# A change to a kernel

A Trainium2 kernel in Tile. Each change is traced through the code before it is run; then its result is given, and at the end why.

## The inputs

From the reference program:

~~~python
D_MODEL = 1024
BATCH = 1
SEQ = 512
DEPTH = 1
CHUNK = 64
Q_BLOCK = 128
D_FF = 2816
FFN_RES_WEIGHT = 0.5
ADA_SUBLAYERS = 3
ADA_WIDTH = ADA_SUBLAYERS * 3 * D_MODEL
MLA_HEADS = 8
MLA_Q_RANK = 256
MLA_KV_RANK = 128
MLA_NOPE = 64
MLA_ROPE = 32
MLA_V = 64
ROPE_THETA = 10000.0
CA_HEADS = 8
CA_HEAD_DIM = 64
CA_LEFT_CHUNKS = 8
CA_BAND = CA_LEFT_CHUNKS + 1
MAX_REL_DIST = 256
CA_WIDTH = CA_HEADS * CA_HEAD_DIM
MLA_OUT_WIDTH = MLA_HEADS * MLA_V
W_IN_COLS = MLA_Q_RANK + MLA_KV_RANK + MLA_ROPE + 3 * CA_WIDTH + 2 * D_MODEL
EPS = 1e-6
NEG_INF = -1e30
kernel_name = "hybrid_mla_chunkattn_macaron_adaln"
_drawn_inputs = setup_inputs
def setup_inputs(seed: int = 0) -> dict:
    key = jax.random.key(seed)
    ks = jax.random.split(key, 24)
    L, D = DEPTH, D_MODEL
    def w(k, shape, fan_in, mult=1.0):
        return jax.random.normal(k, shape, jnp.float32) * (mult * fan_in ** -0.5)
    def gain(k, shape):
        return 1.0 + 0.1 * jax.random.normal(k, shape, jnp.float32)
    offsets = jax.random.randint(ks[2], (BATCH, 1), 0, 64, dtype=jnp.int32) * CHUNK
    positions = offsets + jnp.arange(SEQ, dtype=jnp.int32)[None, :]
    return {
        "x": jax.random.normal(ks[0], (BATCH, SEQ, D), jnp.float32),
        "c": jax.random.normal(ks[1], (BATCH, D), jnp.float32),
        "positions": positions,
        "w_ada": w(ks[3], (L, D, ADA_WIDTH), D),
        "b_ada": 0.1 * jax.random.normal(ks[4], (L, ADA_WIDTH), jnp.float32),
        "ffn1_norm": gain(ks[5], (L, D)),
        "ffn1_w_in": w(ks[6], (L, D, 2 * D_FF), D),
        "ffn1_w_out": w(ks[7], (L, D_FF, D), D_FF),
        "mix_norm": gain(ks[8], (L, D)),
        "w_in": w(ks[9], (L, D, W_IN_COLS), D),
        "mla_q_norm": gain(ks[10], (L, MLA_Q_RANK)),
        "mla_w_uq": w(ks[11], (L, MLA_Q_RANK, MLA_HEADS * (MLA_NOPE + MLA_ROPE)), MLA_Q_RANK),
        "mla_kv_norm": gain(ks[12], (L, MLA_KV_RANK)),
        "mla_w_ukv": w(ks[13], (L, MLA_KV_RANK, MLA_HEADS * (MLA_NOPE + MLA_V)), MLA_KV_RANK),
        "rel_bias": 0.5 * jax.random.normal(ks[14], (L, 2 * MAX_REL_DIST + 1, CA_HEADS), jnp.float32),
        "w_branch_a": w(ks[15], (L, MLA_OUT_WIDTH, D), MLA_OUT_WIDTH),
        "w_branch_b": w(ks[16], (L, CA_WIDTH, D), CA_WIDTH),
        "w_out": w(ks[17], (L, D, D), D),
        "ffn2_norm": gain(ks[18], (L, D)),
        "ffn2_w_in": w(ks[19], (L, D, 2 * D_FF), D),
        "ffn2_w_out": w(ks[20], (L, D_FF, D), D_FF),
        "final_norm": gain(ks[21], (D,)),
    }
def setup_inputs(seed=0):
    import zlib
    import numpy as np
    out = dict(_drawn_inputs(seed))
    spreads = {}
    factors = {'mix_norm': 2.803, 'mla_q_norm': 8.0, 'mla_kv_norm': 3.27}
    for name, (base, spread) in spreads.items():
        noise = np.random.default_rng([zlib.crc32(name.encode()), seed]).standard_normal(out[name].shape)
        drawn = base * np.exp(spread * noise) if base else spread * noise
        out[name] = __import__('jax').numpy.asarray(drawn.astype(out[name].dtype))
    for name, factor in factors.items():
        out[name] = (out[name] * factor).astype(out[name].dtype)
    return out
~~~

## The kernel

This version passes the check below. Parts that the changes do not touch are left out, as marked.

~~~python
import math
from contextlib import ExitStack
import numpy as np
import concourse.bass as bass
import concourse.tile as tile
from concourse import mybir
from concourse.masks import make_identity
F32 = mybir.dt.float32
F32R = mybir.dt.float32r
I32 = mybir.dt.int32
AF = mybir.ActivationFunctionType
ALU = mybir.AluOpType
AX = mybir.AxisListType
PSUM = bass.MemoryType.PSUM
P = 128
S = 512
D = 1024
NT = S // P
KT = D // P
FF = 2816
NF = FF // P
F0 = 3
HEADS = 8
NOPE, ROPE = 64, 32
QD = NOPE + ROPE
HROPE = ROPE // 2
LAT = 256 + 128 + 32
EPS = 1e-6
BIG = 1e30
MLA_SCALE = QD ** -0.5
CA_SCALE = 64 ** -0.5
COL_FFN1, COL_MIX, COL_FFN2, COL_Q, COL_KV, COL_C = 0, 8, 16, 24, 26, 27
COL_B = 35
EARLY = 2
GA = 5
MLA_PLAN = "f2 t0 f2 t1 s0 s1 f1 v0 s2 f1 t2 v1 f2 s3 t3 f1 v2 f1 v3"
TURN_PLAN = "f2 t0 f2 t1 s0 s1 f2 v0 s2 f2 t2 v1 f2 s3 t3 f2 v2 f2 v3"
CA_PLAN = "f2 t0 f2 t1 s0 s1 f2 s2 f2 v0 t2 f2 v1 s3 t3 f2 v2 f1 v3"
END_PLAN = "f3 t0 f2 t1 s0 s1 f2 v0 s2 f2 t2 v1 f2 s3 t3 f2 v2 f0 v3"
NCOL = COL_B + 72
def split_bits(value, bits, parts):
    out = []
    for _ in range(parts - 1):
        _, e = math.frexp(value)
        q = 2.0 ** (e - bits)
        piece = math.floor(value / q) * q
        out.append(piece)
        value -= piece
    out.append(float(np.float32(value)))
    return out
class Head:
    def __init__(self, blk, h, scores, mask, v, out):
        self.blk, self.nc, self.h, self.scores_into, self.mask, self.out = blk, blk.nc, h, scores, mask, out
        self.probs = blk.sc4((P, 10 * P))
        self.st = blk.stat()
        self.v = v
        self.offs = [P * (qi * (qi + 1) // 2) for qi in range(NT)]
        self.pts = {}
    def scores(self, qi):
        nc = self.nc
        n, o = (qi + 1) * P, self.offs[qi]
        s = self.blk.bank("s")
        self.scores_into(s, qi, n)
        p = self.probs[:, o:o + n]
        low, tot, inv = (self.st[:, 4 * qi + i:4 * qi + i + 1] for i in range(3))
        nc.vector.tensor_tensor_reduce(
            p, s[:, :n], self.mask[:, (NT - 1 - qi) * P:], 1.0, 3.0e38, ALU.add, ALU.min, low)
        nc.scalar.activation(p, p, AF.Exp, scale=-1.0, bias=low, accum_out=tot)
        nc.vector.reciprocal(inv, tot)
        nc.vector.tensor_scalar(p, p, inv, None, op0=ALU.mult)
    def turn(self, kb):
        nc = self.nc
        n = (NT - kb) * P
        pt = self.blk.bank("t")
        for i, qi in enumerate(range(kb, NT)):
            o = self.offs[qi] + kb * P
            nc.tensor.transpose(pt[:, i * P:(i + 1) * P], self.probs[:, o:o + P], self.blk.ident)
        pair = self.blk.slot([P, 2, 512], F32R, "pt")
        ph, pl = pair[:, 0], pair[:, 1]
        nc.scalar.copy(ph[:, :n], pt[:, :n])
        nc.vector.tensor_tensor(pl[:, :n], pt[:, :n], ph[:, :n].bitcast(F32), op=ALU.subtract)
        self.pts[kb] = ph, pl
    def values(self, kb):
        mm = self.nc.tensor.matmul
        if kb == 0:
            self.vs = self.blk.v_parts(self.v, self.h)
            self.o = self.blk.bank("o")
        n = (NT - kb) * P
        for i, part in enumerate(self.pts[kb]):
            mm(self.o[:, kb * P:], self.vs[:, kb], part[:, :n], start=kb == 0 and i == 0, stop=kb == NT - 1 and i == 1)
    def finish(self):
        nc, blk, h = self.nc, self.blk, self.h
        o32, b = blk.o32[:, h // 2 % 2], (h % 2) * 64
        main, rest = slice(b, b + 64), slice(64 - b, 128 - b)
        nc.scalar.copy(o32[main], self.o[rest])
        nc.vector.tensor_tensor(o32[main], self.o[main], o32[main], op=ALU.add)
        if h % 2:
            self.out.append(blk.slot([P, 2, S], F32R, "o_hl"))
            blk.split(o32, self.out[-1][:, 0], self.out[-1][:, 1])
class Fill:
    def __init__(self, ahead):
        self.jobs, self.ready, self.run, self.ahead = [], [], None, ahead
    def add(self, prepare, run):
        self.jobs.append((prepare, run))
    def look(self, n):
        while self.jobs and len(self.ready) < n:
            prepare, run = self.jobs.pop(0)
            self.ready.append((run, prepare()))
# ... lines 109 to 122 left out
    def drain(self):
        self(1 << 30)
class Block:
    def __init__(self, tc, io, ctx):
        self.tc, self.nc, self.io = tc, tc.nc, io
        nc = self.nc
        self.fix = ctx.enter_context(tc.tile_pool(name="fix", bufs=1))
        self.ring = ctx.enter_context(tc.tile_pool(name="ring", bufs=3))
        self.main = ctx.enter_context(tc.tile_pool(name="main", bufs=NF))
        self.ps = ctx.enter_context(tc.tile_pool(name="ps", bufs=2, space=PSUM))
        fix = self.fix
        self.x = fix.tile([P, NT, D], F32, tag="x16", name="x_sb")
        dram = ctx.enter_context(tc.tile_pool(name="dram", bufs=1, space=bass.MemoryType.DRAM))
        self.x_home = [dram.tile([P, D], F32, name=f"x_home{t}") for t in range(NT)]
        self.hH = fix.tile([P, KT, S], F32R, name="h_hi")
        self.hL = fix.tile([P, KT, S], F32R, name="h_lo")
        self.ident = fix.tile([P, P], F32, name="ident")
        self.ones = fix.tile([P, P], F32R, name="ones")
        self.cols = fix.tile([P, NCOL], F32, name="cols_sb")
        self.cact = fix.tile([P, KT], F32, name="cact")
        self.neghalf = fix.tile([P, 4], F32, name="neghalf")
        self.scale = [fix.tile([P, KT], F32, name=f"scale{i}") for i in range(3)]
        self.shift = [fix.tile([P, KT], F32, name=f"shift{i}") for i in range(3)]
        self.cos = fix.tile([P, NT, HROPE], F32, name="cos_sb")
        self.sin = fix.tile([P, NT, HROPE], F32, name="sin_sb")
        self.ss = fix.tile([P, NT, 2], F32, name="ss")
        self.rstd = fix.tile([P, NT], F32, name="rstd")
# ... lines 150 to 152 left out
    def bank(self, tag):
        return self.ps.tile([P, 512], F32, tag=tag, name="ps_" + tag, bufs={"mm": 3, "o": 1}.get(tag, 2))
    def slot(self, shape, dtype, name):
        return self.main.tile(list(shape), dtype, tag="slot", name=name, bufs=NF)
    def sc4(self, shape=(P, D), dtype=F32):
        return self.ring.tile(list(shape), dtype, tag="sc4", name="sc4")
    def raw(self, n, src):
        t = self.ring.tile([P, n], F32, tag="raw", name="raw", bufs=4)
        self.nc.sync.dma_start(t, src)
        return t
    def split(self, src, hi, lo, low_engine=None):
        nc = self.nc
        nc.scalar.copy(hi, src)
        (low_engine or nc.vector).tensor_tensor(lo, src, hi.bitcast(F32), op=ALU.subtract)
    def unit(self, n, src, low_engine=None, store=None):
        raw = self.raw(n, src)
        if store:
            hi, lo = (store([P, n], F32R, "w" + p) for p in "hl")
        else:
            hi = self.ring.tile([P, n], F32R, tag="wh", name="wh")
            lo = self.ring.tile([P, n], F32R, tag="wl", name="wl")
        self.split(raw, hi, lo, low_engine or self.low_engine)
        return hi, lo
    def mm3(self, ps, lhs, rhs, start, stop):
        (lh, ll), (rh, rl) = lhs, rhs
        mm = self.nc.tensor.matmul
        mm(ps, lh, rh, start=start, stop=False)
        mm(ps, lh, rl, start=False, stop=False)
        mm(ps, ll, rh, start=False, stop=stop)
    def rsqrt(self, out, mean):
        nc = self.nc
        n = mean.shape[-1]
        nc.gpsimd.tensor_tensor(out, mean, self.neghalf[:, :n], op=ALU.pow)
    def square_half(self, t, hf, junk):
        self.nc.scalar.activation(
            junk, self.x[:, t, hf * 512:(hf + 1) * 512], AF.Square,
            scale=1.0 / 32.0, accum_out=self.ss[:, t, hf:hf + 1])
    def token_rstd(self, t):
        nc = self.nc
        nc.vector.tensor_scalar(self.ss[:, t, 0:1], self.ss[:, t, 0:1], EPS, None, op0=ALU.add)
        nc.vector.tensor_tensor(self.ss[:, t, 0:1], self.ss[:, t, 0:1], self.ss[:, t, 1:2], op=ALU.add)
        self.rsqrt(self.rstd[:, t:t + 1], self.ss[:, t, 0:1])
    def norm_token(self, t, which, xn):
        nc = self.nc
        nc.vector.tensor_scalar(xn, self.x[:, t], self.rstd[:, t:t + 1], None, op0=ALU.mult)
        h32 = xn.rearrange("p (k c) -> p k c", k=KT)
        for g in range(2):
            pt = self.bank("t")
            for j in range(4):
                nc.tensor.transpose(pt[:, j * P:(j + 1) * P], xn[:, (4 * g + j) * P:(4 * g + j + 1) * P], self.ident)
            for j in range(4):
                k = 4 * g + j
                sc, sh = self.scale[which][:, k:k + 1], self.shift[which][:, k:k + 1]
                if j == 0:
                    nc.vector.tensor_scalar(h32[:, k], pt[:, j * P:(j + 1) * P], sc, sh, op0=ALU.mult, op1=ALU.add)
                else:
                    nc.scalar.activation(h32[:, k], pt[:, j * P:(j + 1) * P], AF.Identity, scale=sc, bias=sh)
        ts = slice(t * P, (t + 1) * P)
        self.split(h32, self.hH[:, :, ts], self.hL[:, :, ts])
    def ada_step(self, acc, j, w, first=False):
        if first:
            self.nc.vector.tensor_scalar(acc, w, self.cact[:, j:j + 1], None, op0=ALU.mult)
        else:
            self.nc.vector.scalar_tensor_tensor(acc, w, self.cact[:, j:j + 1], acc, op0=ALU.mult, op1=ALU.add)
    def ada_columns(self, acc, vec):
        nc = self.nc
        res = self.ring.tile([P, KT], F32, tag="adac", name="adac", bufs=2)
        for g in range(0, KT, 4):
            pt = self.bank("t")
            for j in range(4):
                nc.tensor.transpose(pt[:, j * P:(j + 1) * P], acc[:, (g + j) * P:(g + j + 1) * P], self.ident)
            nc.vector.tensor_reduce(res[:, g:g + 4], pt.rearrange("p (j c) -> p j c", j=4), axis=AX.X, op=ALU.add)
        b = COL_B + KT * vec
        nc.vector.tensor_tensor(res, res, self.cols[:, b:b + KT], op=ALU.add)
        return res
    def ada_rows(self, acc, out):
        nc = self.nc
        hi, lo = self.sc4(dtype=F32R), self.sc4(dtype=F32R)
        self.split(acc, hi, lo)
        for hf in range(2):
            cs = slice(hf * 512, (hf + 1) * 512)
            ps = self.bank("t")
            nc.tensor.matmul(ps, self.ones, hi[:, cs], start=True, stop=False)
            nc.tensor.matmul(ps, self.ones, lo[:, cs], start=False, stop=True)
            nc.scalar.mul(out[:, cs], ps, 0.5)
    def ada_vector(self, vec):
        io, nc = self.io, self.nc
        layer, kind = divmod(vec, 3)
        acc = self.main.tile([P, D], F32, tag="ada", name="ada_acc", bufs=1)
        if kind == 2:
            nc.gpsimd.memset(acc, 0.0)
            nc.scalar.dma_start(acc[0:1], io["b_ada"][:, vec * D:(vec + 1) * D])
        for j in range(KT):
            self.ada_step(acc, j, self.raw(D, io["w_ada"][j * P:(j + 1) * P, vec * D:(vec + 1) * D]), j == 0 and kind < 2)
            yield
        if kind == 2:
            self.gate[layer] = self.fix.tile([P, D], F32, tag="gate", name="gate_bc", bufs=2)
            self.ada_rows(acc, self.gate[layer])
        else:
            res = self.ada_columns(acc, vec)
            if kind == 0:
                nc.vector.tensor_copy(self.shift[layer], res)
            else:
                col = (COL_FFN1, COL_MIX, COL_FFN2)[layer]
                nc.vector.scalar_tensor_tensor(
                    self.scale[layer], res, 1.0, self.cols[:, col:col + KT], op0=ALU.add, op1=ALU.mult)
        yield
    def vectors(self, vecs):
        for vec in vecs:
            yield from self.ada_vector(vec)
    @staticmethod
    def advance(gen, n):
        for _ in range(n):
            next(gen, None)
    def rope_angles(self):
        nc, io = self.nc, self.io
        n = NT * HROPE
        work = self.sc4((P, 4, n))
        pos_i = self.ring.tile([P, NT], I32, tag="posi", name="pos_i", bufs=1)
        freq, pos = work[:, 3, :HROPE], work[:, 3, HROPE:HROPE + NT]
        nc.scalar.dma_start(pos_i, io["pos"])
        nc.scalar.dma_start(freq, io["freq"])
        nc.vector.tensor_copy(pos, pos_i)
        ang, q, r = (work[:, i] for i in range(3))
        for t in range(NT):
            nc.vector.tensor_scalar(ang[:, t * HROPE:(t + 1) * HROPE], freq, pos[:, t:t + 1], None, op0=ALU.mult)
        magic = 1.5 * 2.0 ** 23
        nc.vector.tensor_scalar(q, ang, 1.0 / (2.0 * math.pi), magic, op0=ALU.mult, op1=ALU.add)
        nc.vector.tensor_scalar(q, q, magic, None, op0=ALU.subtract)
        big = magic * 2.0 ** 11
        nc.vector.tensor_scalar(r, q, big, big, op0=ALU.add, op1=ALU.subtract)
        nc.vector.tensor_tensor(q, q, r, op=ALU.subtract)
        for piece in split_bits(2.0 * math.pi, 12, 4):
            for part in (r, q):
                nc.vector.scalar_tensor_tensor(ang, part, -piece, ang, op0=ALU.mult, op1=ALU.add)
        lim = 3.1415925
        nc.vector.tensor_scalar(ang, ang, lim, -lim, op0=ALU.min, op1=ALU.max)
        sin = self.sin.rearrange("p t f -> p (t f)")
        cos = self.cos.rearrange("p t f -> p (t f)")
        nc.scalar.activation(sin, ang, AF.Sin)
        nc.scalar.activation(q, ang, AF.Sin, scale=0.5)
        nc.vector.tensor_tensor(q, q, q, op=ALU.mult)
        nc.vector.tensor_scalar(cos, q, -2.0, 1.0, op0=ALU.mult, op1=ALU.add)
    def start(self):
        nc, io = self.nc, self.io
        nc.scalar.dma_start(self.cols, io["cols"])
        engines = {getattr(mybir.EngineType, e) for e in ("PE", "SP", "DVE", "Activation", "Pool")}
        with self.tc.manual_schedule(engines=engines):
            return self.first_units()
    def first_units(self):
        nc, io = self.nc, self.io
        ones = self.ones.bitcast(F32)[:, 0:1]
        gain, bsc = self.cols[:, COL_FFN1:COL_FFN1 + KT], self.cols[:, COL_B + KT:COL_B + 2 * KT]
        base = self.ring.tile([P, KT], F32, tag="adac", name="base", bufs=2)
        banks = [self.bank(tag) for tag in ("mm", "mm", "mm", "o", "s", "s")]
        turned = [self.slot([P, 2, S], F32, "xn_t") for _ in range(KT // 2)]
        xns = [self.slot([P, D], F32, "xn0") for _ in range(NT)]
        accs, raws, units, pts, pas = {}, {}, {}, {}, {}
        def load_ada(k):
            parts = []
            for g in range(2):
                parts.append(self.slot([P, D], F32, "w_first"))
                nc.sync.dma_start(parts[-1], io["w_first"][k, g])
            accs[k] = self.slot([P, 2 * P], F32, "ada0"), parts
        def load_w(k):
            raws[k] = self.raw(2 * F0 * P, io["w1_first"][k])
        def split_w(k):
            hi = self.ring.tile([P, 2 * F0 * P], F32R, tag="wh", name="wh")
            lo = self.ring.tile([P, 2 * F0 * P], F32R, tag="wl", name="wl")
            self.split(raws.pop(k), hi, lo, nc.gpsimd)
            units[k] = hi, lo
        def steps(k, js):
            if k < KT:
                acc, parts = accs[k]
                for j in js:
                    self.ada_step(acc, j, parts[j // 4][:, j % 4 * 2 * P:(j % 4 + 1) * 2 * P], j == 0)
        def turn(k, ts=range(NT)):
            if k not in pts:
                pts[k] = self.bank("t")
            for t in ts:
                nc.tensor.transpose(pts[k][:, t * P:(t + 1) * P], xns[t][:, k * P:(k + 1) * P], self.ident)
        def keep(k):
            nc.scalar.copy(turned[k // 2][:, k % 2], pts.pop(k))
        def gather(k):
            acc, _ = accs.pop(k)
            pas[k] = self.bank("t")
            for i in range(2):
                nc.tensor.matmul(pas[k][:, i:i + 1], acc[:, i * P:(i + 1) * P], ones, start=True, stop=True)
        def vectors(k):
            pa = pas.pop(k)
            sh, sc = self.shift[0][:, k:k + 1], self.scale[0][:, k:k + 1]
            nc.vector.tensor_scalar(sh, pa[:, 0:1], self.cols[:, COL_B + k:COL_B + k + 1], None, op0=ALU.add)
            nc.vector.tensor_scalar(sc, pa[:, 1:2], gain[:, k:k + 1], base[:, k:k + 1], op0=ALU.mult, op1=ALU.add)
            return sc, sh
        def modulate(k, src, sc, sh, between=None):
            h32 = self.sc4((P, S)) if k < KT - 1 else self.main.tile([P, S], F32, tag="ada", name="h32", bufs=1)
            nc.scalar.activation(h32, src, AF.Identity, scale=sc, bias=sh)
            if between:
                between()
            self.split(h32, self.hH[:, k], self.hL[:, k])
        def mms(k, group):
            (hi, lo), (h, l) = units[k], (self.hH[:, k], self.hL[:, k])
            for n, (left, right) in enumerate(((hi, h), (hi, l), (lo, h))):
                for i in group:
                    nc.tensor.matmul(banks[i], left[:, i * P:(i + 1) * P], right,
                                     start=k == 0 and n == 0, stop=k == KT - 1 and n == 2)
        def square(t):
            nc.scalar.activation(xns[t], self.x[:, t], AF.Square, scale=1.0 / 32.0, accum_out=self.ss[:, t, 0:1])
        def rstd(t):
            nc.vector.tensor_scalar(self.ss[:, t, 1:2], self.ss[:, t, 0:1], EPS, None, op0=ALU.add)
            self.rsqrt(self.rstd[:, t:t + 1], self.ss[:, t, 1:2])
        def normed(t):
            nc.vector.tensor_scalar(xns[t], self.x[:, t], self.rstd[:, t:t + 1], None, op0=ALU.mult)
        load_ada(0)
        for t in range(NT):
# ... lines 368 to 391 left out
        turn(0, (2, 3))
        modulate(0, pts.pop(0), sc, sh, lambda: steps(1, range(4)))
        split_w(0)
        turn(1, (2, 3))
# ... lines 396 to 402 left out
        for k in range(KT):
# ... lines 404 to 406 left out
            pairs = [((k + 2, j + 4), (k + 3, j)) for j in range(4)]
            def ahead(js):
                for j in js:
                    for kk, jj in pairs[j]:
                        steps(kk, (jj,))
            early = EARLY if k else 3
            mms(k, range(early))
            if k < KT - 1:
                gather(k + 1)
                sc, sh = vectors(k + 1)
                modulate(k + 1, turned[(k + 1) // 2][:, (k + 1) % 2], sc, sh, lambda: ahead(range(2)))
                ahead(range(2, 4))
            if k + 3 < KT:
                turn(k + 3)
                keep(k + 3)
            if k + 2 < KT:
                split_w(k + 2)
            mms(k, range(early, 2 * F0))
        return banks
    def swiglu(self, psg, psu):
        nc = self.nc
        sc = self.sc4((P, 2, S))
        nc.scalar.activation(sc[:, 0], psg, AF.Silu)
        nc.vector.tensor_tensor(sc[:, 1], sc[:, 0], psu, op=ALU.mult)
        act = self.slot([P, 2, S], F32R, "act")
        self.split(sc[:, 1], act[:, 0], act[:, 1])
        return act
    def ffn_up(self, w1, fs, side, early=0):
        jobs = [(f, gu) for f in fs for gu in range(2)]
        ps, units, acts = {}, {}, []
        def mms(job, ns):
            hi, lo = units[job]
            for k in range(KT):
                cs = slice(k * P, (k + 1) * P)
                self.mm3(ps[job][:, ns], (hi[:, cs], lo[:, cs]), (self.hH[:, k, ns], self.hL[:, k, ns]),
                         k == 0, k == KT - 1)
        for i, job in enumerate(jobs):
            f, gu = job
            units[job] = self.unit(D, w1[f, gu])
            ps[job] = self.bank("o" if f % 2 and gu else "mm")
            if i < early:
                mms(job, slice(0, S // 2))
                if i < early - 1:
                    continue
                for late in jobs[:early]:
                    mms(late, slice(S // 2, S))
            else:
                mms(job, slice(0, S))
            while len(acts) < len(fs) and (fs[len(acts)], 1) in ps:
                n = fs[len(acts)]
                acts.append(self.swiglu(ps[n, 0], ps[n, 1]))
                side(n)
        return acts
    def down(self, lhs, nk, w2, gate, tail, after, store=None):
        nc = self.nc
        nu = nk // 2
        def mms(u, unit, t, ps):
            hi, lo = unit
            for j in range(2):
                k = 2 * u + j
                cs = slice(j * 512, (j + 1) * 512)
                self.mm3(ps[t], lhs(k, t), (hi[:, cs], lo[:, cs]), k == 0, k == nk - 1)
        for hf in range(2):
            cs = slice(hf * 512, (hf + 1) * 512)
            ps = [self.bank(tag) for tag in (("mm", "mm", "mm", "o") if hf else ("s", "s", "t", "t"))]
            held = []
            for u in range(nu):
                unit = self.unit(D, w2[hf][:, 2 * u:2 * u + 2], store=store if hf else None)
                if u < nu - (tail if hf else 1):
                    for t in range(NT):
                        mms(u, unit, t, ps)
                else:
                    held.append((u, unit))
            for t in range(NT):
                for u, unit in held:
                    mms(u, unit, t, ps)
                y32 = self.sc4()
                y = y32[:, cs]
                nc.vector.tensor_tensor(y, ps[t], gate[:, cs], op=ALU.mult)
                nc.vector.tensor_tensor(self.x[:, t, cs], self.x[:, t, cs], y, op=ALU.add)
                self.square_half(t, hf, y)
                if hf:
                    self.token_rstd(t)
                    after(t, y32)
    def v_parts(self, v, h):
        nc = self.nc
        vs = self.vs[:, h % 2]
        o = (h % 2) * 64
        for i in range(2):
            src, dst = v[i][:, :, h * 64:(h + 1) * 64], vs[:, 2 * i:2 * i + 2]
            hi, lo = dst[:, :, o:o + 64], dst[:, :, 64 - o:128 - o]
            nc.scalar.copy(hi, src)
            nc.gpsimd.tensor_tensor(lo, src, hi.bitcast(F32), op=ALU.subtract)
        return vs
    def projection(self, src, evacuate):
        def run(unit):
            hi, lo = unit
            ps = self.bank("mm")
            for k in range(KT):
                cs = slice(k * P, (k + 1) * P)
                self.mm3(ps, (hi[:, cs], lo[:, cs]), (self.hH[:, k], self.hL[:, k]), k == 0, k == KT - 1)
                if k == KT - 1:
                    evacuate(ps)
                yield
        self.fill.add(lambda: self.unit(D, src), run)
    def branch(self, o, src, evacuate):
        def run(unit, m0):
            hi, lo = unit
            for m in (m0, m0 + 1):
                ps = self.bank("mm")
                for k in range(4):
                    cs = slice((m - m0) * 512 + k * P, (m - m0) * 512 + (k + 1) * P)
                    self.mm3(ps, (hi[:, cs], lo[:, cs]), (o[k][:, 0], o[k][:, 1]), k == 0, k == 3)
                    if k == 3:
                        evacuate(m, ps)
                    yield
        return [(lambda m0=m0: self.unit(D, src[:, m0:m0 + 2]), lambda unit, m0=m0: run(unit, m0)) for m0 in range(0, KT, 2)]
    def stat(self):
        return self.main.tile([P, 16], F32, tag="stat", name="stat", bufs=4)
    def latents(self, t, wlat, lat_q, lat_kv, kpe):
        nc = self.nc
        ts = slice(t * P, (t + 1) * P)
        ps = self.bank("s")
        for k in range(KT):
            hi, lo = wlat[k // 2]
            cs = slice(k % 2 * LAT, (k % 2 + 1) * LAT)
            self.mm3(ps[:, :LAT], (self.hH[:, k, ts], self.hL[:, k, ts]), (hi[:, cs], lo[:, cs]), k == 0, k == KT - 1)
        st = self.stat()
        lat = self.sc4((P, 2, 384))
        nc.scalar.activation(lat[:, 0, :256], ps[:, :256], AF.Square, scale=1.0 / 16.0, accum_out=st[:, 0:1])
        nc.scalar.activation(lat[:, 0, 256:], ps[:, 256:384], AF.Square, accum_out=st[:, 1:2])
        nc.vector.tensor_scalar(st[:, 1:2], st[:, 1:2], 1.0 / 128.0, None, op0=ALU.mult)
        nc.vector.tensor_scalar(st[:, 0:2], st[:, 0:2], EPS, None, op0=ALU.add)
        self.rsqrt(st[:, 2:4], st[:, 0:2])
        nc.vector.tensor_scalar(lat[:, 0, :256], ps[:, :256], st[:, 2:3], None, op0=ALU.mult)
        nc.vector.tensor_scalar(lat[:, 0, 256:], ps[:, 256:384], st[:, 3:4], None, op0=ALU.mult)
        nc.scalar.copy(kpe[:, t], ps[:, 384:LAT])
        yield
        pt = self.bank("mm")
        for j in range(3):
            js = slice(j * P, (j + 1) * P)
            nc.tensor.transpose(pt[:, js], lat[:, 0, js], self.ident)
        for j in range(3):
            js = slice(j * P, (j + 1) * P)
            nc.scalar.mul(lat[:, 1, js], pt[:, js], self.cols[:, COL_Q + j:COL_Q + j + 1])
        both = lat[:, 1, :256].rearrange("p (j c) -> p j c", j=2)
        self.split(both, lat_q[0][:, :, ts], lat_q[1][:, :, ts])
        self.split(lat[:, 1, 256:], lat_kv[:, 0, ts], lat_kv[:, 1, ts])
    def rotate(self, v, cos, sin, shape):
        x1, x2 = v
        a, b, c, d = (self.rot[:, i, :math.prod(shape)] for i in range(4))
        if len(shape) > 1:
            a, b, c, d = (z.rearrange("p (h f) -> p h f", h=shape[0]) for z in (a, b, c, d))
        tt = self.nc.vector.tensor_tensor
        tt(a, x1, cos, op=ALU.mult)
        tt(b, x2, sin, op=ALU.mult)
        tt(c, x1, sin, op=ALU.mult)
        tt(d, x2, cos, op=ALU.mult)
        tt(x1, a, b, op=ALU.subtract)
        tt(x2, c, d, op=ALU.add)
    def mla_inputs(self, kpe):
        nc, io, fill = self.nc, self.io, self.fill
        wlat = []
        for u in range(4):
            raw = self.raw(2 * LAT, io["w_lat"][:, 2 * u:2 * u + 2])
            wlat.append([self.slot([P, 2 * LAT], F32R, "wlat") for _ in range(2)])
            self.split(raw, *wlat[-1])
        lat_q = [self.slot([P, 2, S], F32R, "lat_q") for _ in range(2)]
        lat_kv = self.slot([P, 2, S], F32R, "lat_kv")
        self.rot = self.main.tile([P, 4, HEADS * HROPE], F32, tag="ada", name="rot", bufs=1)
        groups = ((0, 512), (512, 256))
        wq_tiles = [self.slot([P, 2, 512], F32R, "wq") for _ in range(3)]
        wq = [[(wq_tiles[k], slice(0, 512)), (wq_tiles[2], slice(k * 256, (k + 1) * 256))] for k in range(2)]
        wkv = [self.slot([P, 2, 512], F32R, "wkv") for _ in range(2)]
        for k in range(2):
            raw = self.raw(768, io["w_uq"][:, k])
            for (tile_, cs), (o, n) in zip(wq[k], groups):
                self.split(raw[:, o:o + n], tile_[:, 0, cs], tile_[:, 1, cs])
        raw = self.raw(D, io["w_ukv"])
# ... lines 586 to 588 left out
        def queries(t):
            ts = slice(t * P, (t + 1) * P)
            q_tok.append(self.slot([P, HEADS * QD], F32, "q_tok"))
            q = q_tok[t]
            for g, (o, n) in enumerate(groups):
                ps = self.bank("mm")
                for k in range(2):
                    tile_, cs = wq[k][g]
                    self.mm3(ps[:, :n], (lat_q[0][:, k, ts], lat_q[1][:, k, ts]), (tile_[:, 0, cs], tile_[:, 1, cs]),
                             k == 0, k == 1)
                nc.scalar.mul(q[:, o:o + n], ps[:, :n], -MLA_SCALE)
# ... lines 600 to 602 left out
            self.rotate((v[:, :, NOPE:NOPE + HROPE], v[:, :, NOPE + HROPE:]), cos, sin, [HEADS, HROPE])
        def keys_values(t):
            ts = slice(t * P, (t + 1) * P)
            for g, (dst, name) in enumerate(((k_tok, "k_tok"), (v_a, "v_a"))):
                if t % 2 == 0:
                    dst.append(self.slot([P, 2, 512], F32, name))
                ps = self.bank("mm")
                self.mm3(ps, (lat_kv[:, 0, ts], lat_kv[:, 1, ts]), (wkv[g][:, 0], wkv[g][:, 1]), True, True)
                nc.scalar.copy(dst[t // 2][:, t % 2], ps)
        parts = []
        for t in range(NT):
            nc.scalar.dma_start(self.x_home[t], self.x[:, t])
            parts.append(self.latents(t, wlat, lat_q, lat_kv, kpe))
        first = lambda t: next(parts[t])
        def second(t):
            next(parts[t], None)
            self.rotate((kpe[:, t, :HROPE], kpe[:, t, HROPE:]), self.cos[:, t], self.sin[:, t], [HROPE])
        first(0)
        first(1)
        second(0)
        first(2)
        second(1)
        queries(0)
        keys_values(0)
        first(3)
# ... lines 628 to 639 left out
    def ca_pair(self, pr):
        nc, io = self.nc, self.io
        pair = []
        def evacuate(kind, ps):
            if not kind:
                pair.append([self.slot([P, 2, S], F32R, "ca_q")])
            else:
                pair[0] += [self.slot([P, 2, S], F32R, "ca_k") for _ in range(2)]
            for i in range(2):
                m, o = slice(i * 64, i * 64 + 64), slice(64 - i * 64, 128 - i * 64)
# ... lines 650 to 660 left out
        for kind in range(2):
            self.projection(io["w_ca"][kind, pr], lambda ps, kind=kind: evacuate(kind, ps))
        return pair
    def ca_values(self, v_b):
        nc, io = self.nc, self.io
        def run(units, c):
            for t in range(NT):
                ts = slice(t * P, (t + 1) * P)
                ps = self.bank("mm")
                for k in range(KT):
                    hi, lo = units[k // 4]
                    cs = slice(k % 4 * 256, (k % 4 + 1) * 256)
                    self.mm3(ps[:, :256], (self.hH[:, k, ts], self.hL[:, k, ts]), (hi[:, cs], lo[:, cs]), k == 0, k == KT - 1)
                    if k == KT - 1:
                        nc.scalar.copy(v_b[t // 2][:, t % 2, c * 256:(c + 1) * 256], ps[:, :256])
                    if k % 2:
                        yield
        for c in range(2):
            self.fill.add(lambda c=c: [self.unit(D, io["w_cav"][c][:, 4 * u:4 * u + 4]) for u in range(2)],
                          lambda units, c=c: run(units, c))
    def cycle(self, cur, nxt, plan):
        if nxt:
            nxt = nxt()
        for op in plan.split():
            if op[0] == "f":
                self.fill(int(op[1:]))
            elif op[0] == "s":
                if nxt:
                    nxt.scores(int(op[1]))
            else:
                getattr(cur, {"t": "turn", "v": "values"}[op[0]])(int(op[1]))
        cur.finish()
        return nxt
    def mix(self, after):
        nc = self.nc
        self.fill = Fill(2)
        with self.tc.manual_schedule(engines={mybir.EngineType.PE}):
            merged = self.attention()
        self.low_engine = nc.vector
        self.x = self.fix.tile([P, NT, D], F32, tag="x16", name="x_back")
        for t in range(NT):
            nc.scalar.dma_start(self.x[:, t], self.x_home[t])
        def lhs(k, t):
            ts = slice(t * P, (t + 1) * P)
            return merged[k][:, 0, ts], merged[k][:, 1, ts]
        self.down(lhs, KT, self.io["w_out"], self.gate[1], KT // 2, after, store=self.slot)
    def attention(self):
        nc, io, fill = self.nc, self.io, self.fill
        gate = []
        def gate_a(m, ps):
            if not gate:
                gate.append(self.fix.tile([P, KT, S], F32, tag="x16", name="gate_a"))
            nc.scalar.activation(gate[0][:, m], ps, AF.Tanh, scale=0.5)
        pairs = [self.ca_pair(0)]
        v_b = [self.slot([P, 2, 512], F32, "v_b") for _ in range(2)]
        self.ca_values(v_b)
        for m in range(KT):
            if m == GA:
                pairs.append(self.ca_pair(1))
            self.projection(io["w_gate"][0, m], lambda ps, m=m: gate_a(m, ps))
        kpe = self.main.tile([P, NT, ROPE], F32, tag="kpe", name="kpe", bufs=1)
        q_tok, k_tok, v_a = self.mla_inputs(kpe)
        self.low_engine = nc.gpsimd
        masks = self.slot([P, 2, 512], F32, "masks")
        self.vs = self.fix.tile([P, 2, NT, P], F32R, tag="gate", name="vs", bufs=2)
        self.o32 = self.main.tile([P, 2, 512], F32, tag="ada", name="o32", bufs=1)
        zmask = masks[:, 0]
        nc.gpsimd.memset(zmask, 0.0)
        nc.gpsimd.memset(zmask[:64, 448:], BIG)
        kT = self.slot([P, 2, S], F32R, "kT")
        qT = self.slot([P, 2, S], F32R, "qT")
        pk = self.bank("t")
        for t in range(NT):
            nc.tensor.transpose(pk[:ROPE, t * P:(t + 1) * P], kpe[:, t], self.ident)
        nc.scalar.copy(kT[NOPE:QD, 0], pk[:ROPE])
        nc.vector.tensor_tensor(kT[NOPE:QD, 1], pk[:ROPE], kT[NOPE:QD, 0].bitcast(F32), op=ALU.subtract)
# ... lines 737 to 739 left out
        def mla_head(h):
# ... lines 741 to 751 left out
            def scores(s, qi, n):
                qs = slice(qi * P, (qi + 1) * P)
                self.mm3(s[:, :n], (qh[:, qs], ql[:, qs]), (kh[:QD, :n], kl[:QD, :n]), True, True)
            return Head(self, h, scores, zmask, v_a, o_a)
        def ca_head(h):
            while not pairs[h // 2] or len(pairs[h // 2][0]) < 3:
                fill(1)
            q, *ks = pairs[h // 2][0]
# ... lines 760 to 764 left out
            def scores(s, qi, n):
                qs = slice(qi * P, (qi + 1) * P)
                nc.tensor.matmul(s[:, :n], q[:, h % 2, qs], k[:, 0, :n], start=True, stop=False)
                nc.tensor.matmul(s[:, :n], q[:, h % 2, qs], k[:, 1, :n], start=False, stop=True)
            return Head(self, h, scores, bias, v_b, o_b)
        cur = mla_head(0)
# ... lines 771 to 774 left out
        for h in range(1, HEADS):
            cur = self.cycle(cur, lambda: mla_head(h), MLA_PLAN)
        def gated_a(m, ps):
            nc.vector.scalar_tensor_tensor(gate[0][:, m], gate[0][:, m], 1.0, ps, op0=ALU.add, op1=ALU.mult)
        ya = self.branch(o_a, io["w_br_a"], gated_a)
        fill.jobs += ya[:1]
        pairs += [self.ca_pair(2), self.ca_pair(3)]
        fill.jobs += ya[1:]
        cur = self.cycle(cur, lambda: ca_head(0), TURN_PLAN)
        for h in range(1, HEADS):
            cur = self.cycle(cur, lambda: ca_head(h), CA_PLAN)
        merged = {}
        tbs = {}
        def gate_b(m, ps):
            tbs[m] = self.sc4((P, 2, 512))
            nc.scalar.activation(tbs[m][:, 0], ps, AF.Tanh, scale=0.5)
        def merge(m, ps):
            tb = tbs.pop(m)
            nc.vector.scalar_tensor_tensor(tb[:, 1], tb[:, 0], 1.0, ps, op0=ALU.add, op1=ALU.mult)
            nc.gpsimd.tensor_tensor(tb[:, 0], tb[:, 1], gate[0][:, m], op=ALU.add)
            merged[m] = self.slot([P, 2, S], F32R, "merged")
            self.split(tb[:, 0], merged[m][:, 0], merged[m][:, 1])
        yb = self.branch(o_b, io["w_br_b"], merge)
        for m in range(KT):
            self.projection(io["w_gate"][1, m], lambda ps, m=m: gate_b(m, ps))
            if m % 2:
                fill.jobs.append(yb[m // 2])
        self.cycle(cur, None, END_PLAN)
        fill.drain()
        return merged
    def build(self):
        nc, io = self.nc, self.io
        self.gate = {}
        self.low_engine = nc.vector
        banks = self.start()
        acts = [self.swiglu(banks[2 * i], banks[2 * i + 1]) for i in range(F0)]
        self.rope_angles()
        gen = self.vectors((2, 4, 3, 5, 7, 6))
        acts += self.ffn_up(io["w1a"], range(F0, NF), lambda f: self.advance(gen, 3))
        self.advance(gen, 99)
        def lhs(k, t):
            ts = slice(t * P, (t + 1) * P)
            return acts[k][:, 0, ts], acts[k][:, 1, ts]
        self.down(lhs, NF, io["w2a"], self.gate[0], 3, lambda t, xn: self.norm_token(t, 1, xn))
        self.mix(lambda t, xn: self.norm_token(t, 2, xn))
        fin = self.fix.tile([P, D], F32, tag="gate", name="final_gain", bufs=2)
        nc.scalar.dma_start(fin, io["final"].to_broadcast([P, D]))
        def finish(t, o32):
            for hf in range(2):
                cs = slice(hf * 512, (hf + 1) * 512)
                nc.vector.scalar_tensor_tensor(
                    o32[:, cs], self.x[:, t, cs], self.rstd[:, t:t + 1], fin[:, cs], op0=ALU.mult, op1=ALU.mult)
                nc.sync.dma_start(io["out"][t * P:(t + 1) * P, cs], o32[:, cs])
        gen = self.vectors((8,))
        acts[:] = self.ffn_up(io["w1b"], range(NF), lambda f: self.advance(gen, f >= 4), early=3)
        self.advance(gen, 99)
        self.down(lhs, NF, io["w2b"], self.gate[2], 3, finish)
def emit(tc, io):
    with ExitStack() as ctx:
        Block(tc, io, ctx).build()
def pack(inputs):
    a = {k: np.asarray(v) for k, v in inputs.items()}
    c = np.ascontiguousarray
    out = {}
    out["x"] = c(a["x"][0])
    col = lambda v: v.reshape(-1, P).T
    out["cols"] = c(np.concatenate([
        col(a["ffn1_norm"][0]), col(a["mix_norm"][0]), col(a["ffn2_norm"][0]),
# ... lines 843 to 849 left out
    for tag, n in (("a", "ffn1"), ("b", "ffn2")):
        w1 = a[n + "_w_in"][0].reshape(KT, P, 2, NF, P)
        out["w1" + tag] = c(w1.transpose(3, 2, 1, 0, 4).reshape(NF, 2, P, D))
        if tag == "a":
            out["w1_first"] = c(w1[:, :, :, :F0].transpose(0, 1, 3, 2, 4).reshape(KT, P, 2 * F0 * P))
        w2 = a[n + "_w_out"][0].reshape(NF, P, 2, 512)
        out["w2" + tag] = c(w2.transpose(2, 1, 0, 3))
    w = a["w_in"][0]
    kmaj = lambda m: m.reshape(KT, P, -1).transpose(1, 0, 2)
    out["w_lat"] = c(kmaj(w[:, :LAT]))
    tiles = lambda m: m.reshape(KT, P, -1, P).transpose(2, 1, 0, 3).reshape(-1, P, D)
    out["w_ca"] = c(np.stack([tiles(w[:, LAT:LAT + 512]), tiles(w[:, LAT + 512:LAT + 1024])]))
    out["w_cav"] = c(kmaj(w[:, LAT + 1024:LAT + 1536]).reshape(P, KT, 2, 256).transpose(2, 0, 1, 3))
# ... lines 863 to 870 left out
    for n in ("a", "b"):
        out["w_br_" + n] = c(a["w_branch_" + n][0].reshape(4, P, KT, P).transpose(1, 2, 0, 3).reshape(P, KT, 512))
    out["w_out"] = c(a["w_out"][0].reshape(KT, P, 2, 512).transpose(2, 1, 0, 3))
    out["final"] = c(a["final_norm"][None])
    return out
FREQ = (
# ... lines 877 to 880 left out
def kernel(**inputs):
# ... lines 882 to 885 left out
    io = {}
    for name, v in arrays.items():
        io[name] = nc.dram_tensor(name, v.shape, mybir.dt.from_np(v.dtype), kind="ExternalInput").ap()
    io["out"] = nc.dram_tensor("out", (S, D), F32, kind="ExternalOutput").ap()
    with tile.TileContext(nc) as tc:
        emit(tc, io)
    r = run_bass_kernel_spmd(nc, [arrays], core_ids=[0])
    return r.results[0]["out"].reshape(1, S, D)
~~~

## The check

Each version is built for the chip and then run in the instruction-level simulator with its race detector on. The run must end, and the outputs must be finite and agree with the reference within bounds. A version can fail by a data race, a semaphore race, a deadlock, NaN or inf, wrong values, a read of memory that it has not written, or a refusal by the build. The simulator fills memory that was never written with NaN and refuses most reads of bytes that still belong to an earlier tile. Tile gives a tile its slot at its first write; tiles of one tag take their slots in the order in which the code first writes them, while other ready work may be reordered; a deadlock over slots is found when the kernel is built.

## Change 1, to the kernel above

~~~diff
--- before.py
+++ after.py
@@ -32,6 +32,9 @@
 COL_FFN1, COL_MIX, COL_FFN2, COL_Q, COL_KV, COL_C = 0, 8, 16, 24, 26, 27
 COL_B = 35
 EARLY = 2
+LAG_DOWN, LAG_OUT = 2, 0
+EARLY_UP, FLUSH_UP = 3, (0, 2)
+FLUSH_LAT = {0: 2, 1: 1}
 GA = 5
 MLA_PLAN = "f2 t0 f2 t1 s0 s1 f1 v0 s2 f1 t2 v1 f2 s3 t3 f1 v2 f1 v3"
 TURN_PLAN = "f2 t0 f2 t1 s0 s1 f2 v0 s2 f2 t2 v1 f2 s3 t3 f2 v2 f2 v3"
@@ -195,6 +198,12 @@
     def norm_token(self, t, which, xn):
         nc = self.nc
         nc.vector.tensor_scalar(xn, self.x[:, t], self.rstd[:, t:t + 1], None, op0=ALU.mult)
+        self.pending.append(lambda: self.turn_token(t, which, xn))
+    def flush(self):
+        if self.pending:
+            self.pending.pop(0)()
+    def turn_token(self, t, which, xn):
+        nc = self.nc
         h32 = xn.rearrange("p (k c) -> p k c", k=KT)
         for g in range(2):
             pt = self.bank("t")
@@ -245,6 +254,7 @@
         for j in range(KT):
             self.ada_step(acc, j, self.raw(D, io["w_ada"][j * P:(j + 1) * P, vec * D:(vec + 1) * D]), j == 0 and kind < 2)
             yield
+        yield True
         if kind == 2:
             self.gate[layer] = self.fix.tile([P, D], F32, tag="gate", name="gate_bc", bufs=2)
             self.ada_rows(acc, self.gate[layer])
@@ -263,7 +273,8 @@
     @staticmethod
     def advance(gen, n):
         for _ in range(n):
-            next(gen, None)
+            if next(gen, None):
+                break
     def rope_angles(self):
         nc, io = self.nc, self.io
         n = NT * HROPE
@@ -431,7 +442,7 @@
         act = self.slot([P, 2, S], F32R, "act")
         self.split(sc[:, 1], act[:, 0], act[:, 1])
         return act
-    def ffn_up(self, w1, fs, side, early=0):
+    def ffn_up(self, w1, fs, side, early=0, flush=()):
         jobs = [(f, gu) for f in fs for gu in range(2)]
         ps, units, acts = {}, {}, []
         def mms(job, ns):
@@ -445,6 +456,8 @@
             units[job] = self.unit(D, w1[f, gu])
             ps[job] = self.bank("o" if f % 2 and gu else "mm")
             if i < early:
+                if i in flush:
+                    self.flush()
                 mms(job, slice(0, S // 2))
                 if i < early - 1:
                     continue
@@ -457,12 +470,12 @@
                 acts.append(self.swiglu(ps[n, 0], ps[n, 1]))
                 side(n)
         return acts
-    def down(self, lhs, nk, w2, gate, tail, after, store=None):
+    def down(self, lhs, nk, w2, gate, tail, after, lag=0, store=None):
         nc = self.nc
         nu = nk // 2
-        def mms(u, unit, t, ps):
+        def mms(u, unit, t, ps, js=(0, 1)):
             hi, lo = unit
-            for j in range(2):
+            for j in js:
                 k = 2 * u + j
                 cs = slice(j * 512, (j + 1) * 512)
                 self.mm3(ps[t], lhs(k, t), (hi[:, cs], lo[:, cs]), k == 0, k == nk - 1)
@@ -478,8 +491,10 @@
                 else:
                     held.append((u, unit))
             for t in range(NT):
-                for u, unit in held:
-                    mms(u, unit, t, ps)
+                for n, (u, j) in enumerate((u, j) for u in range(len(held)) for j in range(2)):
+                    if hf and t > 1 and n == lag:
+                        self.flush()
+                    mms(*held[u], t, ps, (j,))
                 y32 = self.sc4()
                 y = y32[:, cs]
                 nc.vector.tensor_tensor(y, ps[t], gate[:, cs], op=ALU.mult)
@@ -523,11 +538,13 @@
         return [(lambda m0=m0: self.unit(D, src[:, m0:m0 + 2]), lambda unit, m0=m0: run(unit, m0)) for m0 in range(0, KT, 2)]
     def stat(self):
         return self.main.tile([P, 16], F32, tag="stat", name="stat", bufs=4)
-    def latents(self, t, wlat, lat_q, lat_kv, kpe):
+    def latents(self, t, wlat, lat_q, lat_kv, kpe, flush):
         nc = self.nc
         ts = slice(t * P, (t + 1) * P)
         ps = self.bank("s")
         for k in range(KT):
+            if k == flush:
+                self.flush()
             hi, lo = wlat[k // 2]
             cs = slice(k % 2 * LAT, (k % 2 + 1) * LAT)
             self.mm3(ps[:, :LAT], (self.hH[:, k, ts], self.hL[:, k, ts]), (hi[:, cs], lo[:, cs]), k == 0, k == KT - 1)
@@ -612,7 +629,7 @@
         parts = []
         for t in range(NT):
             nc.scalar.dma_start(self.x_home[t], self.x[:, t])
-            parts.append(self.latents(t, wlat, lat_q, lat_kv, kpe))
+            parts.append(self.latents(t, wlat, lat_q, lat_kv, kpe, FLUSH_LAT.get(t)))
         first = lambda t: next(parts[t])
         def second(t):
             next(parts[t], None)
@@ -694,8 +711,7 @@
     def mix(self, after):
         nc = self.nc
         self.fill = Fill(2)
-        with self.tc.manual_schedule(engines={mybir.EngineType.PE}):
-            merged = self.attention()
+        merged = self.attention()
         self.low_engine = nc.vector
         self.x = self.fix.tile([P, NT, D], F32, tag="x16", name="x_back")
         for t in range(NT):
@@ -703,7 +719,7 @@
         def lhs(k, t):
             ts = slice(t * P, (t + 1) * P)
             return merged[k][:, 0, ts], merged[k][:, 1, ts]
-        self.down(lhs, KT, self.io["w_out"], self.gate[1], KT // 2, after, store=self.slot)
+        self.down(lhs, KT, self.io["w_out"], self.gate[1], KT // 2, after, LAG_OUT, store=self.slot)
     def attention(self):
         nc, io, fill = self.nc, self.io, self.fill
         gate = []
@@ -806,16 +822,22 @@
         nc, io = self.nc, self.io
         self.gate = {}
         self.low_engine = nc.vector
+        self.pending = []
         banks = self.start()
+        with self.tc.manual_schedule(engines={mybir.EngineType.PE}):
+            self.layer(banks)
+    def layer(self, banks):
+        nc, io = self.nc, self.io
         acts = [self.swiglu(banks[2 * i], banks[2 * i + 1]) for i in range(F0)]
         self.rope_angles()
         gen = self.vectors((2, 4, 3, 5, 7, 6))
         acts += self.ffn_up(io["w1a"], range(F0, NF), lambda f: self.advance(gen, 3))
-        self.advance(gen, 99)
+        for _ in range(3):
+            self.advance(gen, 99)
         def lhs(k, t):
             ts = slice(t * P, (t + 1) * P)
             return acts[k][:, 0, ts], acts[k][:, 1, ts]
-        self.down(lhs, NF, io["w2a"], self.gate[0], 3, lambda t, xn: self.norm_token(t, 1, xn))
+        self.down(lhs, NF, io["w2a"], self.gate[0], 3, lambda t, xn: self.norm_token(t, 1, xn), LAG_DOWN)
         self.mix(lambda t, xn: self.norm_token(t, 2, xn))
         fin = self.fix.tile([P, D], F32, tag="gate", name="final_gain", bufs=2)
         nc.scalar.dma_start(fin, io["final"].to_broadcast([P, D]))
@@ -826,8 +848,9 @@
                     o32[:, cs], self.x[:, t, cs], self.rstd[:, t:t + 1], fin[:, cs], op0=ALU.mult, op1=ALU.mult)
                 nc.sync.dma_start(io["out"][t * P:(t + 1) * P, cs], o32[:, cs])
         gen = self.vectors((8,))
-        acts[:] = self.ffn_up(io["w1b"], range(NF), lambda f: self.advance(gen, f >= 4), early=3)
-        self.advance(gen, 99)
+        acts[:] = self.ffn_up(io["w1b"], range(NF), lambda f: self.advance(gen, f >= 4), early=EARLY_UP, flush=FLUSH_UP)
+        for _ in range(3):
+            self.advance(gen, 99)
         self.down(lhs, NF, io["w2b"], self.gate[2], 3, finish)
 def emit(tc, io):
     with ExitStack() as ctx:
~~~

### Trace

1. The hunks in order.
 - Constants `LAG_DOWN, LAG_OUT = 2, 0`, `EARLY_UP, FLUSH_UP`, `FLUSH_LAT`.
 - `norm_token` stops after scaling `xn` and queues `turn_token`, which holds the transposes ("t" banks) and the writes of `hH`/`hL`. `flush` pops one entry.
 - `ada_vector` gains `yield True`; `advance` breaks on it. Tags "ada", "gate", "t", "sc4".
 - `ffn_up` gains `flush`; `down` gains `lag` and a per-`j` loop; `latents` gains `flush`.
 - `mix` loses its manual PE block; `layer` runs wholly inside one. `self.pending` is new, and generator draining is repeated three times.

2. Names. `self.pending = []` stands before `self.start()`, and the printed parts of `first_units` never call `norm_token`. The lambda captures `t, which, xn` from `norm_token`'s own arguments, so each entry keeps its own token. `lag=0` precedes `store`; the first `down` call passes `LAG_DOWN` and the one in `mix` passes `LAG_OUT` as the seventh argument, the latter with `store` by keyword, and the last call takes the default. These bind correctly.

3. Down loop indices. For nk=22, nu=11, tail 3, hf=1: units u=0..7 run at once and `held` is [(8,·),(9,·),(10,·)]. The enumeration gives n=0..5 over list index and j, and `mms(*held[u], t, ps, (j,))` expands to real u, unit, t, ps, js. So k=16..21, with stop at k=21 only. For mix, nk=8, nu=4, tail 4: all four are held, n=0..7, start at k=0 and stop at k=7. For hf=0 one unit is held, n=0,1. Every k appears once, in the old order.

4. When are tokens flushed? In `down` with hf=1: t=0 and t=1 queue tokens 0 and 1; t=2 flushes 0 at n=lag (2 or 0, both inside the range) and later queues 2; t=3 flushes 1 and queues 3. Left over: 2, 3. After the first `down`, `latents(0)` flushes 2 at k=2 and `latents(1)` flushes 3 at k=1. After mix, `ffn_up` flushes 2 at i=0 and 3 at i=2. The last `down` uses `finish`, which queues nothing, so its flush is empty and harmless. Nothing remains.

5. Could `hH` be read before its token is written in code order? `first(0)` reads columns 0:128 (token 0, already flushed) and `first(1)` reads token 1. `second(0)`, `first(2)` and `queries(0)` come after token 3's flush. The projections, which read all 512 columns, are only added as jobs by `ca_pair` and the rest; no printed `fill` call precedes `first(1)`. Lines 586 to 588 and 628 to 639 are left out and are not guessed at. In `ffn_up`, `mms(job, slice(0, S // 2))` reads tokens 0 and 1 for i=0,1,2. The second halves run only at i=2, after both flushes. Every visible read follows its writer.

6. "sc4" has 3 slots. Is a pending `xn` kept too long? In the first `down`, t=0 takes A, t=1 B, t=2 C after A's turn is emitted. At t=3 token 1's turn is emitted, then the fourth tile takes A's slot, whose last access, the split in `turn_token(0)`, precedes it. Pending are C and D. No visible sc4 tile is requested before `latents(0)`: weights go to "raw", "wh"/"wl" and "slot". `latents(0)` flushes C, then takes `lat` in B's slot. `latents(1)` flushes D, then takes C's slot. `first(2)` comes after `second(0)` has finished lat0. In the second `ffn_up` the first `swiglu` needs sc4 only after i=2, when both are flushed. At every request the tile displaced has all its accesses earlier in code.

7. PSUM. `turn_token` takes two "t" banks (2 slots). In `down`, hf=0 holds "s","s","t","t"; each is released by the multiply with `gate`, which precedes hf=1. hf=1 accumulates in mm×3 and o, so a flush inside those groups touches other banks. In `latents` the open group sits in "s". The Trainium skill's PSUM page says `first_mm` clears bits only in its own 2 KiB bank, so transposes elsewhere cannot break the open sum. In `ffn_up`, jobs (0,0),(0,1),(1,0) hold three mm banks while the turns use "t". No group is disturbed.

8. Generators. One vector now yields eight empties, a True, one empty. With advance 3 over f=3..21 (19 calls): vector 1 reaches True at call 3, each later one needs four calls (tail plus two steps, three, three, True), giving True for the fifth at call 19. The first `advance(gen, 99)` finishes the fifth, steps the sixth and breaks at True; the second finishes it; the third finds an exhausted generator, whose default None never breaks. So `gate[0]`, `gate[1]`, both scales and both shifts are written before use. For vec 8, `range(f >= 4)` gives one step for f=4..21: 18 calls for 10 yields. `gate[2]` is written in time.

9. Tags held across `yield True`. "ada" has one slot: each `acc` is read out by `ada_columns` or `ada_rows` before the next vector's first write, and `rot` and `o32` come after the six are drained. "gate" has 2 slots, in order gate0, gate1, vs, fin, gate2; vs follows gate0's last read in `down`, fin follows gate1's, and gate2 follows attention, where vs ends. `ada_rows` holds two sc4 tiles after `swiglu` is through with its own. Closed.

10. Does fixing PE order over the whole layer deadlock? PE follows code order, and first writes within a tag follow it too. A cycle would need a tile whose slot belongs to a tile with a later access. Steps 6, 7 and 9 exclude it for sc4, t, ada and gate. "wh"/"wl" (3 slots): three early jobs hold three, and the fourth unit is made after the late halves; `down`'s tail 3 holds three, and the next unit comes after the loop over t. "mm" and "o": (f,0) in mm and (f,1) in o for odd f, both mm for even f, consumed by `swiglu` before the next pair. "slot" requests keep their old code order. The `with` in `start` ends before `layer` begins, so the blocks do not nest.

11. Hazards of delayed turning. The turn reads `xn`, `scale`, `shift` and `ident`, not `self.x`, so `x_home` stores and `gate_a` in tag x16 are unaffected. New `hH` columns from the tokens that mix's own `down` queues are written after `fill.drain()` has emitted every old reader, and Tile orders write after read. The operands of transposes and activations are the old ones, so legality is unchanged.

12. Weighing. No printed line yields a fault. The riskiest new access is token 2's and 3's `xn` staying in a three-slot ring beyond `down`; it is closed by `if k == flush` preceding `lat = self.sc4(...)`, and by `if i in flush` preceding the late halves. Residual doubt lies in the left-out lines and the longer PE block. The forecast is that it passes.

Verdict before the run: it passes the check (chance of passing: 88 in 100).

### Result

The version passed the check.

## Why change 1 passed

A near version deadlocked:

~~~text
DeadlockException: Deadlock detected!
Tile wh_6514 (needed by I-6516, InstTensorCopy from kernel.py::168) is waiting for a slot of tag 'wh' (without tag= or offset=, a tile's tag is its name) of pool 'ring' (bufs=3); all of that tag's slots are held by wh_6381, wh_6432, wh_6463.
Tile raw_6750 (needed by I-6751, InstDMACopy from kernel.py::164) is waiting for a slot of tag 'raw' (without tag= or offset=, a tile's tag is its name) of pool 'ring' (bufs=4); all of that tag's slots are held by raw_6512, raw_6651, raw_6682, raw_6719.
If the tiles on a line above must be live at the same time, raise bufs= for their tag or give some of them another tag.
[cut]
~~~

From that version to this one:

~~~diff
--- before.py
+++ after.py
@@ -34,5 +34,5 @@
 EARLY = 2
 LAG_DOWN, LAG_OUT = 2, 0
-EARLY_UP, FLUSH_UP = 4, (0, 2)
+EARLY_UP, FLUSH_UP = 3, (0, 2)
 FLUSH_LAT = {0: 2, 1: 1}
 GA = 5
~~~

The tightest place is the early group of `ffn_up`. Each of the first `early` jobs calls `self.unit(D, w1[f, gu])`, which takes one "wh" and one "wl" slot, and "ring" gives those tags `bufs=3`. The late halves, `mms(late, slice(S // 2, S))`, read every early unit again, so no early unit is released until the loop over `jobs[:early]`, which comes after the last early unit is written.

With `EARLY_UP, FLUSH_UP = 3, (0, 2)` three units fill three slots; the late halves are emitted at i=2, before the fourth unit's first write, so a slot comes free.

With 4, the fourth `hi` needs a slot while the three holders still have reads on PE, the late halves, which the fixed PE order places after the fourth job's own first-half matmuls, and those need that `hi`. The message shows this: `wh_6514`, needed by an InstTensorCopy (likely the `nc.scalar.copy(hi, src)` of `split`), waits, and all slots are held by three tiles. `raw_6512` is likely the raw tile that this copy should read, so "raw" backs up behind it and `raw_6750` waits too. The rule is in the code (`bufs=3`, the two-pass loop) and in the message. The PSUM banks are not the limit: the fourth job, (1,1), takes "o", so "mm" still holds three tiles in its 3 banks.

On a chip. No chip run of this version is shown, and a pass in the simulator leaves that open.

The trace in hindsight. The forecast was right. Step 10 decided it: "three early jobs hold three, and the fourth unit is made after the late halves", exactly the count that the near version breaks. Steps 5 and 6 close the reads of `hH` and the three "sc4" slots.

Step 8's count holds on a recount: "each later one needs four calls (tail plus two steps, three, three, True)", "giving True for the fifth at call 19". Calls 1 to 3 together take eight empties and then True; each later vector needs three more calls plus one, which is four, so the fifth comes at 3+16=19: the count stands.

No step's conclusion is false, but step 10's "consumed by `swiglu` before the next pair" does not hold in the early group, where job (1,0) takes its "mm" bank before the first `swiglu`; as step 7 counts, the three banks suffice. Step 5 rests partly on left-out lines. The pass settles the doubt over the longer PE block.

To carry over. When a loop takes several ring tiles and a later pass reads them all again on an engine whose order is fixed, count the tiles of the tag that this engine uses before that pass against the tag's `bufs`, and check that a tile beyond that number is first used there only after the pass.
